# A change to a kernel

A Trainium2 kernel in raw Bass. Each change is traced through the code before it is run; then its result is given, and at the end why.

## The inputs

From the reference program:

~~~python
D_MODEL = 1024
BATCH = 1
SEQ = 512
DEPTH = 2
HEAD_DIM = 64
N_TOK_HEADS = 12
N_KV_HEADS = 3
GQA_GROUP = N_TOK_HEADS // N_KV_HEADS
N_MEM_HEADS = 4
N_MEM = 256
Q_W = N_TOK_HEADS * HEAD_DIM
KV_W = N_KV_HEADS * HEAD_DIM
QM_W = N_MEM_HEADS * HEAD_DIM
IN_W = Q_W + 2 * KV_W + QM_W
MIX_WIDTH = Q_W + QM_W
D_FF = -(-8 * D_MODEL // (3 * 256)) * 256
N_MIXERS = 3
BLOCK = 128
A_RADIUS = 128
C_GROUPS = ((128, 1), (512, 4), (2048, 16))
ROPE_THETA = 500000.0
ROPE_DIMS = HEAD_DIM // 4
AXIAL_THETA = 10000.0
GRID_W = 64
EPS = 1e-6
N_A = (DEPTH + 2) // N_MIXERS
N_B = (DEPTH + 1) // N_MIXERS
ATTN_SCALE = HEAD_DIM ** -0.5
DEPTH_2 = 1
RW_HEADS = 8
RW_HEAD_DIM = 64
RW_DIM = RW_HEADS * RW_HEAD_DIM
W_LORA = 64
A_LORA = 64
G_LORA = 128
GN_EPS = 64e-5
MLA_HEADS = 8
QK_NOPE = 64
QK_ROPE = 32
V_HEAD = 64
Q_LORA = 384
KV_LORA = 256
ROPE_THETA_2 = 10000.0
Q_BLOCK = 128
N_GROUPS = 4
EXPERTS_PER_GROUP = 8
N_EXPERTS = N_GROUPS * EXPERTS_PER_GROUP
TOP_K = 2
D_EXPERT = 256
def setup_inputs(seed=0):
    out = dict(first_inputs(seed))
    for name, value in second_inputs(seed + 1).items():
        if name != "x":
            out[name + "_2"] = value
    return out
def setup_inputs(seed=0):
    import zlib
    import numpy as np
    out = dict(_drawn_inputs(seed))
    spreads = {}
    factors = {'mem_norm_g': 2.865,
     'attn_sink': 8.0,
     'qk_norm_g': 7.762,
     'g_ffn_post': 2.87,
     'mix_norm_g_2': 5.446,
     'rw_w_up_2': 27.824,
     'rw_a0_2': 5.454,
     'rw_k_k_2': 24.824,
     'rw_k_a_2': 3.383,
     'rw_gn_w_2': 46.59,
     'rw_gn_b_2': 55.077,
     'mla_g_qa_2': 8.0,
     'mla_g_kva_2': 7.623,
     'ffn_norm_g_2': 14.521,
     'moe_b_group_2': 38.606,
     'moe_b_router_2': 44.701,
     'final_norm_g_2': 7.788}
    for name, (base, spread) in spreads.items():
        noise = np.random.default_rng([zlib.crc32(name.encode()), seed]).standard_normal(out[name].shape)
        drawn = base * np.exp(spread * noise) if base else spread * noise
        out[name] = __import__('jax').numpy.asarray(drawn.astype(out[name].dtype))
    for name, factor in factors.items():
        out[name] = (out[name] * factor).astype(out[name].dtype)
    return out
~~~

## The kernel

This version passes the check below. Parts that the changes do not touch are left out, as marked.

~~~python
from contextlib import ExitStack, nullcontext
import numpy as np
import concourse.bass as bass
from concourse import mybir
F32 = mybir.dt.float32
I32 = mybir.dt.int32
F32R = mybir.dt.float32r
U32 = mybir.dt.uint32
ALU = mybir.AluOpType
ACT = mybir.ActivationFunctionType
AX = mybir.AxisListType.X
P = 128
# ... lines 13 to 22 left out
def const_table():
    parts, at = [], [0]
    def put(name, a):
        a = np.asarray(a, np.float32)
        if a.ndim == 1:
            a = np.broadcast_to(a[None, :], (P, a.shape[0]))
# ... lines 29 to 34 left out
    put("ident", np.eye(P))
# ... lines 36 to 49 left out
    up = lambda n: (sc // (2 * n) == tc // (2 * n)) & (sc % (2 * n) < n) & (tc % (2 * n) >= n)
# ... lines 51 to 85 left out
    last = None
class Mark:
    counting = True
    def __init__(self, sem, by, step=1):
        self.sem, self.by, self.step, self.n, self.at = sem, by, step, 0, {}
    def up(self, *name):
        self.n += self.step
        self.at[name] = self.n
        self.by.last = (self.sem, self.n)
        return self.sem, self.step
# ... lines 96 to 98 left out
def build(nc, I, out, hn_scr, y_scr, x_scr, consts):
    with ExitStack() as ctx:
        marks = []
        def mark(name, by, step=1):
            marks.append(Mark(ctx.enter_context(nc.semaphore(name)), by, step))
            return marks[-1]
        pe, vec, act, pool, queue = [Order() for _ in range(5)]
# ... lines 106 to 109 left out
        def place(name, col, n, dt=F32):
            assert 0 <= col and col + n <= AR_N, (name, col, n)
            if dt == F32:
                return arena[:, col:col + n]
            return nc.alloc_sbuf_tensor_at(name, [P, n], dt, offset=arena_at + 4 * col)[:, :]
        def both(name, col, n):
            return place(name, col, n), place(name + "r", col, n, F32R)
# ... lines 117 to 119 left out
        Xf = place("X", 0, 4096)
# ... lines 121 to 125 left out
        C = place("C", top, NCONST)
        k_ = lambda n: C[:, CONST[n][0]:CONST[n][1]]
        ident = k_("ident")
        g0 = -(-(top + NCONST) // 8) * 8
        GC = place("GC", g0, 104)[:, 0:103]
# ... lines 131 to 136 left out
        st = place("st", st0, 900)
        stp = [0]
        def small(n):
            stp[0] += n
            assert stp[0] <= 900
            return st[:, stp[0] - n:stp[0]]
        U0 = -(-(st0 + 900) // 8) * 8
        T16f, T16r = both("T16", U0, 4096)
        T16 = i4(T16f)
        PBf = place("PB", U0 + 16384, 4096)
        PB = PBf.rearrange("p (b h n) -> p b h n", b=2, h=4)
        PB2 = place("PB2", U0 + 19456, 1024)
        HL = [place(f"HL{x}", U0 + 20480 + 768 * x, 768) for x in range(2)]
        KMS = place("KMS", U0 + 22016, 2048, F32R).rearrange("p (v h m) -> p v h m", v=2, h=4)
        VM = place("VM", U0 + 24064, 512).rearrange("p (k m) -> p k m", k=2)
        MEMT = place("MEMT", U0 + 24576, 2048).rearrange("p (k m) -> p k m", k=8)
        ROW, ROWr = both("ROW", U0 + 26624, 1024)
        KMH = place("KMH", U0 + 27648, 512)
        GR = place("GR", U0 + 20480, P)[0:103, :]
        WH = [both("WH0", U0 + 15360, 4096), both("WH1", U0 + 20480, 4096)]
        ZW = both("ZW", U0 + 24576, 2048)
        FTc = [both(f"FT{q}", U0 + 4096 + 4096 * q, 4096 if q < 2 else 3072) for q in range(3)]
        def at(name, col, n):
            assert col + n <= 27648, name
            return place(name, U0 + col, n)
        sink, qkg, rb = small(12), small(128), small(36)
        rw = small(288).rearrange("p (k n) -> p k n", n=36)
        posi, nhalf, nsink = small(4), small(8), small(12)
        eps6 = 1e-6
        seat, freed = {}, [None] * 8
        class Turn:
            def __init__(self, ids):
                self.ids, self.n = list(ids), 0
        allb, mainb, sideb = Turn(range(8)), Turn(range(6)), Turn((6, 7))
        def bank(e, key, by, step, of=allb):
            b = of.ids[of.n % len(of.ids)]
            of.n += 1
            if freed[b] is not None:
                e.wait_ge(*freed[b][0][freed[b][1]])
            freed[b] = (by, step)
            key = key if isinstance(key, tuple) else (key,)
            assert key not in seat or not Mark.counting, key
            seat[key] = b
            return ps[b]
        held = lambda *key: ps[seat.get(key, 0) if Mark.counting else seat[key]]
        def mm(e, o, l, r, start, stop):
            return e.matmul(o, l, r, start=start, stop=stop, skip_group_check=True)
# ... lines 184 to 187 left out
        def tr(e, o, i):
            n = i.shape[0]
            return e.transpose(o, i, ident[0:n, 0:n])
# ... lines 191 to 263 left out
        MEMI, XSC = i4(PBf), i4(place("XSC", U0 + 9728, 4096))
# ... lines 265 to 286 left out
        def v_norm_turned(e, tag, i):
            src, nt, D_, scr, g, dst = NORMS[tag]
            for k0 in range(0, D_ // P, 4):
# ... lines 290 to 292 left out
                e.tensor_tensor(dst[:, k0:k0 + n, i * P:(i + 1) * P], iv, g[:, k0:k0 + n].unsqueeze(2).broadcast_to((P, n, P)),
# ... lines 294 to 319 left out
        def a_split(e, hi, view, *name):
            e.wait_ge(*v_half[name])
            e.activation(view(hi[1]), view(hi[0]), ACT.Copy).then_inc(*a_half.up(*name))
# ... lines 323 to 340 left out
        KM = place("KM", U0 + 15872, 512).rearrange("p (i m) -> p i m", i=2)
        def p_mkv_bank(e, l, i, between=lambda k: None):
# ... lines 343 to 345 left out
            for k in range(8):
                between(k)
                t = mm(e, bk, MEMT[:, k, i * P:(i + 1) * P], w[:, k, :], k == 0, k == 7)
            t.then_inc(*p_mkv.up("mkv", l, i))
            slot_done[MKV(l)] = (p_mkv, ("mkv", l, 1))
        def a_mkv_bank(e, l, i):
            e.wait_ge(*p_mkv["mkv", l, i])
            bk = held("mkv", l, i)
            e.activation(KM[:, i, :], bk[:, 0:256], ACT.Copy).then_inc(*a_mkv.up("km", l, i))
            e.activation(VM[:, i, :], bk[:, 256:512], ACT.Copy).then_inc(*a_mkv.up("vm", l, i))
        def v_mkv_split(e, l, i, hp):
# ... lines 357 to 360 left out
            o4 = KMH.rearrange("p (v h r d) -> p v h r d", v=2, h=2, r=2)
# ... lines 362 to 368 left out
        def p_mkv_turn(e, l, i, hp):
            bk = bank(e, ("kms", l, i, hp), a_mkv, ("kms", l, i, hp))
            e.wait_ge(*v_mkv["split", l, i, hp])
            for x in range(4):
                t = tr(e, bk[:, x * P:(x + 1) * P], KMH[:, x * P:(x + 1) * P])
            t.then_inc(*p_mkv.up("kms", l, i, hp))
        def a_mkv_turn(e, l, i, hp):
            e.wait_ge(*p_mkv["kms", l, i, hp])
            e.activation(KMS[:, :, 2 * hp:2 * hp + 2, i * P:(i + 1) * P], held("kms", l, i, hp).rearrange(
                "p (v h q) -> p v h q", v=2, h=2), ACT.Copy).then_inc(*a_mkv.up("kms", l, i, hp))
        p_qkv, v_qkv, a_qkv = mark("qkv_bank", pe), mark("qkv_step", vec), mark("qkv_moved", act)
        QKV = place("QKV", U0 + 4096, 5632).rearrange("p (i n) -> p i n", i=NT)
        TM = place("TM", U0 + 14848, 1024)
        QST = place("QST", U0 + 9728, 4096, F32R).rearrange("p (b h t) -> p b h t", b=2, h=4)
        KST = place("KST", U0 + 13824, 2048, F32R).rearrange("p (b v t) -> p b v t", b=2, v=2)
# ... lines 384 to 386 left out
        def p_qkv_bank(e, l, i, c):
# ... lines 388 to 390 left out
            for k in range(8):
                t = mm(e, bk[:, 0:n], HT[:, k, i * P:(i + 1) * P], w[:, k, :], k == 0, k == 7)
# ... lines 393 to 492 left out
        def a_qkv_bank(e, l, i, c):
            c0, n = CHUNKS[c]
            e.wait_ge(*p_qkv["qkv", l, i, c])
            e.activation(QKV[:, i, c0:c0 + n], held("qkv", l, i, c)[:, 0:n], ACT.Copy).then_inc(*a_qkv.up("out", l, i, c))
# ... lines 497 to 510 left out
        def v_rope_first(e):
# ... lines 512 to 517 left out
            cb = k_("cosp").rearrange("p (i c) -> p i c", i=NT).unsqueeze(2).broadcast_to((P, NT, 15, 8))
            sb_ = k_("sinp").rearrange("p (i c) -> p i c", i=NT).unsqueeze(2).broadcast_to((P, NT, 15, 8))
            v_rotate(e, v_qkv, x1, x2, x1, x2, cb, sb_, TM[:, 0:480].rearrange("p (i h c) -> p i h c", i=NT, c=8),
                     TM[:, 480:960].rearrange("p (i h c) -> p i h c", i=NT, c=8), "ready", 0)
        def v_head_norm(e, i):
# ... lines 523 to 535 left out
            e.tensor_tensor(H, H, rs.unsqueeze(2).broadcast_to((P, 15, 64)), ALU.mult).then_inc(*v_qkv.up("h", i))
            e.wait_ge(*vec.last)
            e.tensor_tensor(H[:, 0:12, :], H[:, 0:12, :], qkg[:, 0:64].unsqueeze(1).broadcast_to((P, 12, 64)),
                            ALU.mult).then_inc(*v_qkv.up("hq", i))
            e.tensor_tensor(H[:, 12:15, :], H[:, 12:15, :], qkg[:, 64:128].unsqueeze(1).broadcast_to((P, 3, 64)),
# ... lines 541 to 544 left out
            v_rotate(e, v_qkv, G5[:, :, :, 0, :], G5[:, :, :, 1, :], G5[:, :, :, 0, :], G5[:, :, :, 1, :],
                     cx.unsqueeze(1).broadcast_to((P, 15, 2, 16)), sx.unsqueeze(1).broadcast_to((P, 15, 2, 16)),
# ... lines 547 to 552 left out
        p_att, v_att, a_att = mark("att_bank", pe), mark("att_step", vec), mark("att_moved", act)
        AST = [[small(4) for _ in range(5)] for _ in range(2)]
        PTB = T16f.rearrange("p (b k n) -> p b k n", b=2, k=4)
        PTC = at("PTC", 24064, 2048).rearrange("p (k n) -> p k n", k=4)
        def unit(l, g, i):
            u = dict(name=(l, g, i), b=i % 2, scale=SCALE, mask=None, sink=None)
            qs, gb = slice(i * P, (i + 1) * P), g % 2
            if l == 2:
                n = (i + 1) * P
                u.update(n=n, scale=float(MSCALE), mask=k_("causal")[:, 512 - n:512], pt=PTC, o=YMT[:, 2 * g:2 * g + 2, qs],
                         qk=lambda h: [(QTh[0:96, h, qs], KTh[0:96, h, 0:n])],
                         pv=lambda h, k: VV[:, k, 4 * g + h, :], own=True)
                return u
            u.update(pt=PTB[:, u["b"]], o=HT[:, 2 * g:2 * g + 2, qs])
            if g == 3:
                u.update(n=256, qk=lambda h: [(QST[:, gb, h, qs], KMS[:, v, h, :]) for v in range(2)],
                         pv=lambda h, k: VM[:, k, 64 * h:64 * h + 64], own=True)
# ... lines 570 to 572 left out
            u.update(n=(k1 - k0) * P, qk=lambda h: [(QST[:, gb, h, qs], KST[:, gb, v, ks]) for v in range(2)],
                     pv=lambda h, k: QKV[:, k0 + k, 960 + 64 * g:1024 + 64 * g], own=False)
# ... lines 575 to 580 left out
        def before(units, n, gap):
            return units[n - gap] if n >= gap else None
        def p_scores(e, u):
            for h in range(4):
                by = (v_att, ("max", u["name"], h)) if u["mask"] is not None else (a_att, ("exp", u["name"], h))
                bk = bank(e, ("s", u["name"], h), *by)
                pairs = u["qk"](h)
                for z, (l_, r_) in enumerate(pairs):
                    t = mm(e, bk[:, 0:u["n"]], l_, r_, z == 0, z == len(pairs) - 1)
                t.then_inc(*p_att.up("s", u["name"], h))
        def v_maxima(e, u, old):
            mS, ngm, den, rden, ske = AST[u["b"]]
            n, b = u["n"], u["b"]
            if old:
                e.wait_ge(*p_att["turned", old])
            for h in range(4):
                bk = held("s", u["name"], h)
                e.wait_ge(*p_att["s", u["name"], h])
                if u["mask"] is not None:
                    e.tensor_tensor_reduce(PB[:, b, h, 0:n], bk[:, 0:n], u["mask"], 1.0, -3.0e38, ALU.add, ALU.max,
                                           mS[:, h:h + 1]).then_inc(*v_att.up("max", u["name"], h))
                else:
                    e.tensor_reduce(mS[:, h:h + 1], bk[:, 0:n], AX, ALU.max).then_inc(*v_att.up("max", u["name"], h))
            e.wait_ge(*vec.last)
            if u["sink"] is not None:
                e.scalar_tensor_tensor(ngm, mS, -u["scale"], nsink[:, u["sink"]], ALU.mult, ALU.min).then_inc(
                    *v_att.up("ngm", u["name"]))
                e.wait_ge(*vec.last)
                e.tensor_tensor(ske, ngm, sink[:, u["sink"]], ALU.add).then_inc(*v_att.up("m", u["name"]))
            else:
                e.tensor_scalar(ngm, mS, -u["scale"], None, ALU.mult).then_inc(*v_att.up("m", u["name"]))
        def a_exps(e, u, old):
            mS, ngm, den, rden, ske = AST[u["b"]]
            n, b = u["n"], u["b"]
            if old:
                e.wait_ge(*p_att["turned", old])
            e.wait_ge(*v_att["m", u["name"]])
            for h in range(4):
                src = PB[:, b, h, 0:n] if u["mask"] is not None else held("s", u["name"], h)[:, 0:n]
                e.activation(PB[:, b, h, 0:n], src, ACT.Exp, bias=ngm[:, h:h + 1], scale=u["scale"],
                             accum_out=den[:, h:h + 1]).then_inc(*a_att.up("exp", u["name"], h))
            if u["sink"] is not None:
# ... lines 623 to 643 stand in the diff
        def turned(u, k):
            return p_att[("turned", u["name"]) if k == u["n"] // P - 1 else ("t", u["name"], k)]
        def a_turns(e, u, old):
# ... lines 647 to 667 stand in the diff
            if u["own"]:
                for h in range(4):
# ... lines 670 to 683 stand in the diff
            bk = bank(e, ("q", l, g, i), a_att, ("q", l, g, i))
            e.wait_ge(*v_att["ql", l, g, i])
            for h in range(4):
                t = tr(e, bk[:, h * P:(h + 1) * P], hl[:, h * P:(h + 1) * P])
            t.then_inc(*p_att.up("q", l, g, i))
            if g < 3:
                bk = bank(e, ("k", l, g, i), a_att, ("k", l, g, i))
                e.wait_ge(*v_att["kl", l, g, i])
                for v in range(2):
                    t = tr(e, bk[:, v * P:(v + 1) * P], hl[:, 512 + v * P:640 + v * P])
                t.then_inc(*p_att.up("k", l, g, i))
        def hl_before(l, g, i):
            if i >= 2:
                return p_att[("k" if g < 3 else "q"), l, g, i - 2]
            return p_att["k", l, g - 1, i + 2] if g else None
        def v_prepare(e, l, g, i):
# ... lines 700 to 705 left out
            e.tensor_scalar(o4[:, :, 0, :].bitcast(I32), q4.bitcast(I32), -4096, None, ALU.bitwise_and).then_inc(
                *v_att.up("qh", l, g, i))
            e.wait_ge(*vec.last)
            e.tensor_tensor(o4[:, :, 1, :], q4, o4[:, :, 0, :], ALU.subtract).then_inc(*v_att.up("ql", l, g, i))
            if g < 3:
                k2 = QKV[:, i, 768 + 64 * g:832 + 64 * g].unsqueeze(1).broadcast_to((P, 2, 64))
                kv = hl[:, 512:768].rearrange("p (v r d) -> p v r d", v=2, r=2)
                e.tensor_scalar(kv[:, 0].bitcast(I32), k2.bitcast(I32), -4096, None, ALU.bitwise_and).then_inc(
                    *v_att.up("kh", l, g, i))
                e.wait_ge(*vec.last)
                e.tensor_tensor(kv[:, 1], k2, kv[:, 0], ALU.subtract).then_inc(*v_att.up("kl", l, g, i))
        def a_prepare(e, l, g, i):
            gb = g % 2
            if g >= 2:
                e.wait_ge(*p_att["s", (l, g - 2, 3), 3])
            e.wait_ge(*p_att["q", l, g, i])
            e.activation(QST[:, gb, :, i * P:(i + 1) * P], held("q", l, g, i).rearrange("p (h q) -> p h q", h=4),
                         ACT.Copy).then_inc(*a_att.up("q", l, g, i))
            if g < 3:
                e.wait_ge(*p_att["k", l, g, i])
                e.activation(KST[:, gb, :, i * P:(i + 1) * P], held("k", l, g, i)[:, 0:256].rearrange(
                    "p (v q) -> p v q", v=2), ACT.Copy).then_inc(*a_att.up("k", l, g, i))
        def prepared_before(n):
            g = n // 4
            return [(g + 1, i) for i in ((0,), (1,) if g else (0, 1), (2, 3), ())[n % 4]] if g < 3 else []
        MEM_AT = {3: (1, 0), 6: (1, 1)}
        def made_ready(e, l, n, prepare, memory):
            for g, i in prepared_before(n):
                prepare(e, l, g, i)
            if n in MEM_AT:
                memory(e, l, *MEM_AT[n])
        def p_attention(e, l, names):
            us = [unit(*n) for n in names]
            for n in range(2):
                if n and l < 2:
                    made_ready(e, l, n, p_prepare, p_mkv_turn)
                p_scores(e, us[n])
            for n, u in enumerate(us):
                p_turns(e, u)
                if n + 2 < len(us):
                    if l < 2:
                        made_ready(e, l, n + 2, p_prepare, p_mkv_turn)
                        if (n + 2) % 4 == 0:
                            g = (n + 2) // 4
                            e.wait_ge(*a_att["k" if g < 3 else "q", l, g, 3])
                            if g == 3:
                                e.wait_ge(*a_mkv["kms", l, 1, 1])
                    p_scores(e, us[n + 2])
                p_values(e, u)
        def v_attention(e, l, names, olds=None):
            us = [unit(*n) for n in names]
            v_maxima(e, us[0], None)
            if l < 2:
                made_ready(e, l, 1, v_prepare, v_mkv_split)
            for n, u in enumerate(us):
                v_divide(e, u)
                if n + 1 < len(us):
                    v_maxima(e, us[n + 1], before(names, n + 1, 2))
                if n:
                    v_out(e, us[n - 1])
                v_turns(e, u, before(names, n, 1 if l == 2 else 2))
                if n + 2 < len(us) and l < 2:
                    made_ready(e, l, n + 2, v_prepare, v_mkv_split)
            v_out(e, us[-1])
        def a_attention(e, l, names):
            us = [unit(*n) for n in names]
            a_exps(e, us[0], None)
            if l < 2:
                made_ready(e, l, 1, a_prepare, a_mkv_turn)
            for n, u in enumerate(us):
                if n + 1 < len(us):
                    a_exps(e, us[n + 1], before(names, n + 1, 2))
                a_turns(e, u, before(names, n, 1 if l == 2 else 2))
                if n + 2 < len(us) and l < 2:
                    made_ready(e, l, n + 2, a_prepare, a_mkv_turn)
        p_post, v_post, a_post = mark("post_bank", pe), mark("post_step", vec), mark("post_squared", act)
        MS_H, MS, RS, MS2, RS2 = small(8), small(4), small(4), small(4), small(4)
        OB = [place(f"OB{i}", U0 + 8192 + i * D, D) for i in range(NT)]
        XS = [place(f"XS{i}", U0 + 4096 + i * D, D) for i in range(NT)]
        JB, WT = place("JB", U0 + 12288, D), place("WT", U0 + 18432, D)
        ZH, ZL = both("ZH", U0 + 7168, 4096), both("ZL", U0 + 11264, 4096)
        POST = {}
        for l in range(2):
            POST["wo", l] = dict(o=lambda i: OB[i], junk=lambda i: JB, scr=lambda i: XS[i], g=gcol("g_ffn_pre", l),
                                 split=((T16f, T16r), (HTf, HTr)))
            POST["dn", l] = dict(o=lambda i: T16[:, i], junk=lambda i: T16[:, i], scr=lambda i: PB2 if i % 2 else WT,
                                 g=gcol("g_mix_pre", 1) if l == 0 else gcol("mix_norm_g_2"),
                                 split=(ZH, ZL) if l else None)
        def p_post_turn(e, tag, i, of=allb):
            scr = POST[tag]["scr"](i)
            for q in range(2):
# ... lines 797 to 812 left out
        def v_post_out(e, tag, i, q):
            g = POST[tag]["g"]
            e.wait_ge(*p_post[(*tag, "T", i, q)])
            e.tensor_tensor(HT[:, 4 * q:4 * q + 4, i * P:(i + 1) * P], k4(held(tag, "T", i, q)),
                            g[:, 4 * q:4 * q + 4].unsqueeze(2).broadcast_to((P, 4, P)), ALU.mult).then_inc(
# ... lines 818 to 863 left out
        def a_post_step(e, tag, i):
# ... lines 865 to 870 left out
            if i and z["split"]:
                hi = z["split"][0]
                for x in ((), (), (0, 1, 2), (3,))[i - 1] if tag == ("dn", 1) else (i - 1,):
                    e.wait_ge(*v_half[(*tag, x)])
                    e.activation(tile_of(x)(hi[1]), tile_of(x)(hi[0]), ACT.Copy).then_inc(*a_half.up(*tag, x))
# ... lines 876 to 881 left out
        def p_wo(e, l):
            tag = ("wo", l)
            e.wait_ge(*v_att["o", (l, 3, 3)])
            for i in range(NT):
                for h in range(2):
# ... lines 887 to 890 left out
                    for k in range(8):
                        t = mm(e, bk, HT[:, k, i * P:(i + 1) * P], w[:, k, :], k == 0, k == 7)
# ... lines 893 to 916 left out
        TMPG = [place(f"TG{q}", U0 + 19456 + 512 * q, 512) for q in range(2)]
# ... lines 918 to 920 left out
        def p_gate_bank(e, l, c, q, j, ts=slice(0, 512)):
            wv = halves(GUJ(l, c))
            by = (v_gu, ("t1" if j == 0 else "t2", l, c, q))
            bk = bank(e, ("gu", l, c, q, j), *by) if ts.start == 0 else held("gu", l, c, q, j)
# ... lines 925 to 1072 left out
        ZI = place("ZI", 2560, 1026).rearrange("p (b t) -> p b t", t=513)
# ... lines 1074 to 1130 left out
        def a_columns(e):
            first = a_rows(e, 0)
            seen = 0
            for s4, (c0, nc_) in enumerate(ZC):
                for q in range(nc_):
# ... lines 1136 to 1144 left out
                    e.activation(ZI[:, c % 2, 1:513], held("z", c), ACT.Copy).then_inc(*a_z.up("zi", c))
# ... lines 1146 to 1162 left out
        for q, base_ in enumerate((place("SET0", 0, 2560), at("SET1", 7168, 2560))):
            SETS.append((v4(base_[:, 0:1024]), base_[:, 1024:1536], base_[:, 1536:2048], base_[:, 2048:2560], small(8)))
        y_, yc, q_ = [place(n, 2560 + 512 * q, 512) for q, n in enumerate(("yv", "yc", "yq"))]
# ... lines 1166 to 1181 left out
        C1 = -0.5 * float(np.exp(-0.5))
# ... lines 1183 to 1191 left out
        over_rows = lambda ap: ap.unsqueeze(2).broadcast_to((P, 8, 64))
        by_head = lambda ap: ap.rearrange("p (i n) -> p i n", n=64)
        def p_by_token(e, name, src, sel, by, step):
            bk = bank(e, name, by, step, sideb)
            for m in range(4):
                t = mm(e, bk[:, 2 * m:2 * m + 2], src[:, m * P:(m + 1) * P], SEL[sel], True, True)
            t.then_inc(*p_rw.up(*name))
        def p_to_rows(e, name, src, by, step):
            bk = bank(e, name, by, step, sideb)
            for m in range(4):
                t = mm(e, bk[:, m * P:(m + 1) * P], src[:, m * P:(m + 1) * P], ident, True, True)
            t.then_inc(*p_rw.up(*name))
        def p_rows(e, j):
# ... lines 1205 to 1209 left out
            mm(e, bk, wu[:, cs], Z[0:64, 12, :], True, True).then_inc(*p_rw.up("w", j))
            bk = bank(e, ("a", j), a_rw, ("a", j), sideb)
            mm(e, bk, au[:, cs], Z[64:128, 12, :], True, True).then_inc(*p_rw.up("a", j))
# ... lines 1213 to 1221 left out
            mm(e, bk, k_("bones"), T1, True, True).then_inc(*p_rw.up("bon", j))
            yield from (12, 13)
        def a_rows(e, j):
# ... lines 1225 to 1232 left out
            e.activation(T5, k0_, ACT.Copy, scale=gcol("rw_k_k_2")[:, js]).then_inc(*a_rw.up("kk1", j))
# ... lines 1234 to 1279 left out
            e.scalar_tensor_tensor(ARt[:, :, 0:128], v4(T0), -1.0, v4(T5), ALU.mult, ALU.mult).then_inc(*v_rw.up("at", j))
# ... lines 1281 to 1297 left out
        def p_gate(e, j, of):
            bk = bank(e, ("gate", j), v_rw, ("yr", j), of)
            mm(e, bk, gu[:, j * P:(j + 1) * P], Z[:, 13, :], True, True).then_inc(*p_rw.up("gate", j))
        def p_group_norm(e, j):
            e.wait_ge(*v_rw["y", j, 1])
            bk = bank(e, ("mean", j), v_rw, ("yc", j), sideb)
            mm(e, bk, k_("bmean"), y_, True, True).then_inc(*p_rw.up("mean", j))
# ... lines 1305 to 1346 left out
        def p_front(e, j):
# ... lines 1348 to 1351 left out
            for mp in range(2):
                bks = [bank(e, ("gm", j, mp, hh), v_rw, ("gm", j, mp, hh), mainb) for hh in range(2)]
                for m in (2 * mp, 2 * mp + 1):
                    for x, L in ((0, BH), (128, KH)):
                        for cc, cr in enumerate(SIDES):
                            for hh, hs in enumerate(SIDES):
                                o0 = m % 2 * 256 + x
                                t = mm(e, bks[hh][cr, o0:o0 + 128].rearrange("p (x n) -> p x n", x=2), of_chunk(L, m, cc)[hs],
# ... lines 1360 to 1363 left out
            for m in range(4):
                for cc, cr in enumerate(SIDES):
                    for hh, hs in enumerate(SIDES):
                        t = mm(e, bks[hh][cr, m * 64:m * 64 + 64], ARt[hs, m, 64 * cc:64 * cc + 64], of_chunk(BH, m, cc)[hs],
# ... lines 1368 to 1380 left out
            for it in range(8):
                m, hh, hs = item(it)
                for cr in SIDES:
                    t = mm(e, bk[cr, it * 64:it * 64 + 64], GM[cr, it, 128:192], Vt[cr, m, hs], True, True)
            t.then_inc(*p_rw.up("us", j))
            yield
        def a_front(e, j):
# ... lines 1388 to 1390 left out
            for x, dst in enumerate((VT[j % 2], Kt, Bt)):
                e.wait_ge(*p_rw["T", j, x])
                e.activation(dst, v4(held("T", j, x)), ACT.Copy).then_inc(*a_rw.up("T", j, x))
# ... lines 1394 to 1396 left out
            e.activation(AU.rearrange("p (h m) n -> p m h n", h=2)[:, :, :, 0:64], halves_of(held("T", j, 3)), ACT.Copy).then_inc(
# ... lines 1398 to 1400 left out
            e.activation(AU[:, :, 64:128], i8(held("us", j)), ACT.Copy).then_inc(*a_rw.up("us", j))
            yield
        def v_front(e, j):
# ... lines 1404 to 1406 left out
            for mp in range(2):
                e.wait_ge(*p_rw["gm", j, mp])
                for hh in range(2):
                    e.tensor_tensor(GM[:, 4 * hh + 2 * mp:4 * hh + 2 * mp + 2, :],
                                    held("gm", j, mp, hh).rearrange("p (i n) -> p i n", i=2),
                                    k_("mgram").unsqueeze(1).broadcast_to((P, 2, 256)), ALU.mult).then_inc(
# ... lines 1413 to 1417 left out
            for hh in range(2):
                e.tensor_tensor(XX[:, 4 * hh:4 * hh + 4, 0:64], held("low", j, hh)[:, 0:256].rearrange("p (m n) -> p m n", m=4),
                                k_("low1").unsqueeze(1).broadcast_to((P, 4, 64)), ALU.mult).then_inc(*v_rw.up("low", j, hh))
            e.wait_ge(*v_rw["gm", j, 1, 1])
            e.tensor_tensor(XX[:, :, 64:128], GM[:, :, 0:64], k_("up1").unsqueeze(1).broadcast_to((P, 8, 64)), ALU.mult).then_inc(
# ... lines 1423 to 1425 left out
            e.tensor_tensor(XX.rearrange("p i (x n) -> p i x n", x=2), XX.rearrange("p i (x n) -> p i x n", x=2),
                            k_("ident64").unsqueeze(1).unsqueeze(1).broadcast_to((P, 8, 2, 64)), ALU.add).then_inc(
# ... lines 1428 to 1430 left out
        def p_middle(e, j):
            GM, Vt = GMS[j % 2], VT[j % 2]
            for lv, n in enumerate(LEVELS):
                x = lv % 2
                e.wait_ge(*g_rw["lm", j, lv])
                for q in range(2):
                    bk = bank(e, ("t1", j, lv, q), a_rw, ("t1", j, lv, q), mainb)
                    e.wait_ge(*(v_rw["x", j, lv - 1, q] if lv else v_rw["x0", j]))
                    for r in range(4):
                        it = 4 * q + r
                        for cr in SIDES:
                            t = mm(e, bk[cr, r * 64:r * 64 + 64], LM[x][cr, it, :], XX[cr, it, 0:64], True, True)
                    t.then_inc(*p_rw.up("t1", j, lv, q))
                    yield
                for q in range(2):
                    bk = bank(e, ("x", j, lv, q), v_rw, ("x", j, lv, q), mainb)
                    e.wait_ge(*a_rw["t1", j, lv, q])
                    for r in range(4):
                        it = 4 * q + r
                        if n < 32:
                            for cr in SIDES:
                                mm(e, bk[cr, r * P:r * P + 64], XX[cr, it, 64:128], T1b[cr, it, :], True, True)
                        for cr in SIDES:
                            t = mm(e, bk[cr, r * P + 64:r * P + 128], T1b[cr, it, :], XX[cr, it, 64:128], True, True)
# ... lines 1455 to 1457 left out
            for q in range(2):
                bk = bank(e, ("pp", j, q), a_rw, ("pp", j, q), mainb)
                e.wait_ge(*v_rw["x", j, 4, q])
                for r in range(4):
                    it = 4 * q + r
                    for cr in SIDES:
                        t = mm(e, bk[cr, r * P:r * P + 128], XX[cr, it, 64:128], AU[cr, it, :], True, True)
# ... lines 1465 to 1468 left out
            for two in pairs:
                for cc, cr in enumerate(SIDES):
                    for it in two:
                        m, hh, hs = item(it)
                        t = mm(e, fb[cc][hs, m * 64:m * 64 + 64], PP[cr, it, 0:64], Bt[cr, m, hs], True, True)
# ... lines 1474 to 1476 left out
            for two in pairs:
                for cc, cr in enumerate(SIDES):
                    for it in two:
                        m, hh, hs = item(it)
                        mm(e, eb_[cc][hs, m * 64:m * 64 + 64], Bt[cr, m, hs], PP[cr, it, 64:128], True, False)
                for cc, cr in enumerate(SIDES):
                    for it in two:
                        m, hh, hs = item(it)
                        t = mm(e, eb_[cc][hs, m * 64:m * 64 + 64], Kt[cr, m, hs], Vt[cr, m, hs], False, True)
            t.then_inc(*p_rw.up("e", j))
            qb = [bank(e, ("q2", j, cc), v_rw, ("q2", j, cc), mainb) for cc in range(2)]
            for two in pairs:
                for cc, cr in enumerate(SIDES):
                    for it in two:
                        m, hh, hs = item(it)
                        t = mm(e, qb[cc][hs, m * 64:m * 64 + 64], PP[cr, it, 0:64], GM[cr, it, 64:128], True, True)
            t.then_inc(*p_rw.up("q2", j))
            yb = [bank(e, ("out", j, cc), v_rw, ("y", j, cc), sideb) for cc in range(2)]
            for two in pairs:
                for cc, cr in enumerate(SIDES):
                    for it in two:
                        m, hh, hs = item(it)
                        mm(e, yb[cc][hs, m * 64:m * 64 + 64], PP[cr, it, 64:128], GM[cr, it, 64:128], m == 0, False)
                for cc, cr in enumerate(SIDES):
                    for it in two:
                        m, hh, hs = item(it)
                        mm(e, yb[cc][hs, m * 64:m * 64 + 64], Vt[cr, m, hs], GM[cr, it, 192:256], False, False)
            yield
        def a_middle(e, j):
            for lv in range(5):
                for q in range(2):
                    e.wait_ge(*p_rw["t1", j, lv, q])
                    e.activation(T1b[:, 4 * q:4 * q + 4, :], held("t1", j, lv, q)[:, 0:256].rearrange("p (i n) -> p i n", i=4),
                                 ACT.Copy).then_inc(*a_rw.up("t1", j, lv, q))
# ... lines 1511 to 1513 left out
            for q in range(2):
                e.wait_ge(*p_rw["pp", j, q])
                e.activation(PP[:, 4 * q:4 * q + 4, :], v4(held("pp", j, q)), ACT.Copy).then_inc(*a_rw.up("pp", j, q))
# ... lines 1517 to 1519 left out
        def v_middle(e, j):
# ... lines 1521 to 1534 left out
            for cc in range(2):
                e.tensor_tensor(by_half(Fm, cc), m4(held("f", j, cc)), k_("ident64").unsqueeze(1).broadcast_to((P, 4, 64)),
# ... lines 1537 to 1539 left out
            for cc in range(2):
                e.tensor_tensor(by_half(Ec, cc), m4(held("e", j, cc)),
                                Wc.rearrange("p (m c) -> p m c", c=2)[:, :, cc:cc + 1].broadcast_to((P, 4, 64)),
# ... lines 1543 to 1550 left out
        def p_scan(e, j):
# ... lines 1552 to 1555 left out
            for c in range(1, 7):
                bk = bank(e, ("st", j, c), v_rw, ("st", j, c), of)
                e.wait_ge(*v_rw["st", j, c - 1])
                for hh in range(2):
                    hs = slice(64 * hh, 64 * hh + 64)
                    t = mm(e, bk[hs, 0:64], Fm[hs, c * 64:c * 64 + 64], Sst[hs, c * 64:c * 64 + 64], True, True)
# ... lines 1562 to 1565 left out
            for two in pairs:
                for cc, cr in enumerate(SIDES):
                    for it in two:
                        m, hh, hs = item(it)
                        c = 2 * m + cc
                        if c:
                            t = mm(e, held("out", j, cc)[hs, m * 64:m * 64 + 64], Sst[hs, c * 64:c * 64 + 64], Q2[hs, m, cr],
# ... lines 1573 to 1624 left out
        VV = at("VV", 22016, 2048).rearrange("p (i h d) -> p i h d", i=4, h=8)
# ... lines 1626 to 1678 left out
        def a_latent(e, other):
# ... lines 1680 to 1682 left out
            for name, dst, n in (("cq", CQ, 384), ("ck", CK, 288)):
                for i in range(NT):
                    if i % 2 == 0:
                        e.wait_ge(*p_la[name, i])
                        e.activation(dst[:, i, :], held(name, i)[:, 0:n], ACT.Copy).then_inc(*a_la.up(name, i))
# ... lines 1688 to 1695 left out
            for i in range(NT):
                e.wait_ge(*p_la["qu", i, 0])
                e.activation(QS[:, i, 0:4, :], held("qu", i, 0)[:, 0:384].rearrange("p (h d) -> p h d", h=4),
                             ACT.Copy).then_inc(*a_la.up("qu", i, 0))
            for i in range(NT):
                for h in range(2):
                    e.wait_ge(*p_la["kv", i, h])
                    b4 = held("kv", i, h).rearrange("p (h d) -> p h d", h=4)
                    e.activation(KF[:, i, 4 * h:4 * h + 4, 0:64], b4[:, :, 0:64], ACT.Copy).then_inc(*a_la.up("k", i, h))
                    e.activation(VV[:, i, 4 * h:4 * h + 4, :], b4[:, :, 64:128], ACT.Copy).then_inc(*a_la.up("v", i, h))
            for q in range(4):
                a_split(e, GX, chunk(1024 * q), "gx", q)
            for g in range(2):
                for s, dst in ((0, QTh), (1, KTh)):
                    for h in (0, 2):
                        e.wait_ge(*p_la["hT", g, s, h])
                        e.activation(dst[0:96, h, :], held("hT", g, s, h)[0:96, :], ACT.Copy).then_inc(
                            *a_la.up("hT", g, s, h))
                a_attention(e, 2, order_of(2, g))
        def v_latent(e, other):
# ... lines 1716 to 1773 left out
            e.tensor_copy(KF[:, :, :, 64:96], CK[:, :, 256:288].unsqueeze(2).broadcast_to((P, 4, 8, 32))).then_inc(*v_la.up("kf"))
# ... lines 1775 to 1786 left out
        def p_branches(e):
            hh = (k3(GX[1]), k3(HTr))
            e.wait_ge(*v_rw["yr", 3])
            e.wait_ge(*v_att["o", (2, 1, 3)])
# ... lines 1791 to 1852 left out
        def v_hn_turn(e, i):
            fng = gcol("ffn_norm_g_2")
            for q in range(2):
                e.wait_ge(*p_ou["hn", i, q])
                e.tensor_tensor(HT[:, 4 * q:4 * q + 4, i * P:(i + 1) * P], k4(held("hn", i, q)),
                                fng[:, 4 * q:4 * q + 4].unsqueeze(2).broadcast_to((P, 4, P)), ALU.mult).then_inc(
# ... lines 1859 to 1981 left out
            e.tensor_tensor(MM_[:, i, :], OH[:, 0, i, :], OH[:, 1, i, :], ALU.add).then_inc(*v_ro.up("both", i))
        def p_router(e):
# ... lines 1984 to 1992 left out
            for n in range(8):
                x = n % 2
                e.wait_ge(*v_ro["ohb", n])
                mm(e, bk[:, 0:NB], OHP[x], OHB[x], n == 0, n == 7).then_inc(*p_ro.up("idx", n))
# ... lines 1997 to 2003 left out
        def v_router(e):
# ... lines 2005 to 2012 left out
            two = lambda ap: ap.unsqueeze(1).broadcast_to((P, 2, 4, 32))
# ... lines 2014 to 2019 left out
            e.tensor_tensor(TQ, OH, two(POS), ALU.mult).then_inc(*m)
# ... lines 2021 to 2072 left out
            e.tensor_tensor(XB3, XEND[0:1, :].unsqueeze(1).broadcast_to((1, NX, 32)),
                            k_("iota")[0:1, 0:NX].unsqueeze(2).broadcast_to((1, NX, 32)), ALU.is_le).then_inc(*v_ro.up("xb"))
# ... lines 2075 to 2158 left out
        def v_expert_x(e, n):
            for hf in range(2):
                e.wait_ge(*p_mo["xT", n, hf])
                e.tensor_tensor(XTm[n % 2][:, 4 * hf:4 * hf + 4, :], k4(held("xT", n, hf)),
                                fg[:, 4 * hf:4 * hf + 4].unsqueeze(2).broadcast_to((P, 4, P)), ALU.mult).then_inc(
# ... lines 2164 to 2200 left out
        def a_expert_down(e, n):
            e.wait_ge(*p_mo["aT", n])
            e.activation(AT_[n % 2], held("aT", n)[:, 0:256].rearrange("p (k t) -> p k t", k=2), ACT.Copy).then_inc(
# ... lines 2204 to 2207 left out
            e.activation(YB[n % 2][:, 0:512], held("y", n, 0), ACT.Copy).then_inc(*a_mo.up("y", n, 0))
# ... lines 2209 to 2242 left out
                    e.sem_inc(m.sem, m.at.get(("last",), 0) - m.at["first",])
# ... lines 2244 to 2279 left out
        def sync(e):
            for i in range(NT):
                e.dma_start(X[:, i], I["x"][0, i * P:(i + 1) * P, :]).then_inc(*d_x[i].up("all"))
            e.dma_start(C[:, 0:P], consts[:, 0:P]).then_inc(*d_first.up("ident"))
# ... lines 2284 to 2337 left out
        def tensor(e):
            e.wait_ge(*d_first["gains"])
            tr(e, bank(e, "gc", v_norm, ("gc",))[:, 0:16], GR[0:16]).then_inc(*p_norm.up("gc"))
            for l in range(2):
                p_qkv_second(e) if l else p_qkv_first(e)
                e.wait_ge(*a_att["k", l, 0, 3])
# ... lines 2344 to 2469 left out
~~~

## The check

Each version is built for the chip and then run in the instruction-level simulator with its race detector on. The run must end, and the outputs must be finite and agree with the reference within bounds. A version can fail by a data race, a semaphore race, a deadlock, NaN or inf, wrong values, a read of memory that it has not written, or a refusal by the build. The simulator fills memory that was never written with NaN and refuses most reads of bytes that still belong to an earlier tile.

## Change 1, to the kernel above

~~~diff
--- before.py
+++ after.py
@@ -623,21 +623,16 @@
                 e.activation(ske, ske, ACT.Exp).then_inc(*a_att.up("exp", u["name"], 3))
         def v_divide(e, u):
             mS, ngm, den, rden, ske = AST[u["b"]]
-            n, b = u["n"], u["b"]
             e.wait_ge(*a_att["exp", u["name"], 3])
             if u["sink"] is not None:
                 e.tensor_tensor(den, den, ske, ALU.add).then_inc(*v_att.up("den", u["name"]))
                 e.wait_ge(*vec.last)
             e.reciprocal(rden, den).then_inc(*v_att.up("rden", u["name"]))
-            e.wait_ge(*vec.last)
-            for h in range(4):
-                ph = PB[:, b, h, 0:n]
-                e.tensor_scalar(ph, ph, rden[:, h:h + 1], None, ALU.mult).then_inc(*v_att.up("p", u["name"], h))
+        on_vec = lambda k: k % 2 == 1
         def p_turns(e, u):
-            e.wait_ge(*v_att["p", u["name"], 3])
+            e.wait_ge(*a_att["exp", u["name"], 3])
             for k in range(u["n"] // P):
-                by = (v_att if k == 1 else a_att, ("pt", u["name"], k))
-                bk = bank(e, ("t", u["name"], k), *by)
+                bk = bank(e, ("t", u["name"], k), v_att if on_vec(k) else a_att, ("pt", u["name"], k))
                 for x, h in enumerate((0, 2, 1, 3)):
                     t = tr(e, bk[:, x * P:(x + 1) * P], PB[:, u["b"], h, k * P:(k + 1) * P])
                 t.then_inc(*(p_att.up("turned", u["name"]) if k == u["n"] // P - 1 else p_att.up("t", u["name"], k)))
@@ -647,21 +642,28 @@
             if old:
                 e.wait_ge(*p_att["pv", old])
             for k in range(u["n"] // P):
-                if k != 1:
+                if not on_vec(k):
                     e.wait_ge(*turned(u, k))
                     e.activation(u["pt"][:, k, :], held("t", u["name"], k), ACT.Copy).then_inc(*a_att.up("pt", u["name"], k))
         def v_turns(e, u, old):
-            if u["n"] > P:
-                if old:
-                    e.wait_ge(*p_att["pv", old])
-                e.wait_ge(*turned(u, 1))
-                e.tensor_copy(u["pt"][:, 1, :], held("t", u["name"], 1)).then_inc(*v_att.up("pt", u["name"], 1))
+            if old and u["n"] > P:
+                e.wait_ge(*p_att["pv", old])
+            for k in range(u["n"] // P):
+                if on_vec(k):
+                    e.wait_ge(*turned(u, k))
+                    e.tensor_copy(u["pt"][:, k, :], held("t", u["name"], k)).then_inc(*v_att.up("pt", u["name"], k))
         def p_values(e, u):
             bk = bank(e, ("o", u["name"]), v_att, ("o", u["name"]))
             nk = u["n"] // P
+            rden = AST[u["b"]][3]
+            e.wait_ge(*v_att["rden", u["name"]])
+            for h in range(4):
+                r, m = h % 2, h // 2
+                mm(e, bk[64 * r:64 * r + 64, 256 + m * P:256 + (m + 1) * P], rden[:, h:h + 1].broadcast_to((P, 64)), ident,
+                   True, True)
             for k in range(nk):
                 if not u["own"]:
-                    e.wait_ge(*(v_att if k == 1 else a_att)["pt", u["name"], k])
+                    e.wait_ge(*(v_att if on_vec(k) else a_att)["pt", u["name"], k])
                     for r in range(2):
                         t = mm(e, bk[64 * r:64 * r + 64, 0:256], u["pv"](0, k), u["pt"][:, k, 256 * r:256 * r + 256],
                                k == 0, k == nk - 1)
@@ -670,14 +672,14 @@
                     r, m = h % 2, h // 2
                     for k in range(nk):
                         if h == 0:
-                            e.wait_ge(*(v_att if k == 1 else a_att)["pt", u["name"], k])
+                            e.wait_ge(*(v_att if on_vec(k) else a_att)["pt", u["name"], k])
                         t = mm(e, bk[64 * r:64 * r + 64, m * P:(m + 1) * P], u["pv"](h, k),
                                u["pt"][:, k, (2 * r + m) * P:(2 * r + m + 1) * P], k == 0, k == nk - 1)
             t.then_inc(*p_att.up("pv", u["name"]))
         def v_out(e, u):
             e.wait_ge(*p_att["pv", u["name"]])
-            e.tensor_copy(u["o"], held("o", u["name"])[:, 0:256].rearrange("p (m q) -> p m q", m=2)).then_inc(
-                *v_att.up("o", u["name"]))
+            two = held("o", u["name"]).rearrange("p (x m q) -> p x m q", x=2, m=2)
+            e.tensor_tensor(u["o"], two[:, 0], two[:, 1], ALU.mult).then_inc(*v_att.up("o", u["name"]))
         evac_q = lambda l, g, i: ("q", l, g, i)
         def p_prepare(e, l, g, i):
             hl = HL[i % 2]
~~~

### Trace

1. The hunks, in order.
 - `v_divide`: drops the four in-place `tensor_scalar` on `PB[:, b, h, 0:n]` and the `vec.last` wait before them; the `("p", name, h)` increments of `v_att` go. `on_vec` (odd k) is new.
 - `p_turns`: waits on `a_att["exp", name, 3]` instead of `v_att["p", name, 3]`; odd k banks are freed by `v_att`.
 - `a_turns`, `v_turns`: the copy of k = 3 moves from ScalarE to VectorE.
 - `p_values`: waits for `rden`; four matmuls write columns 256 to 511 of the "o" bank. The `pt` waits follow `on_vec`.
 - `v_out`: `tensor_copy` becomes a `tensor_tensor` of the two halves of the "o" bank.

2. Removed `p` increments: does any printed line still wait for `("p", ...)`? The only printed waiter was `p_turns`, and it is changed. `Mark.up` counts, so later names of `v_att` take new values consistently.

3. PB, first trip. `a_exps` writes `PB[:, b, h, 0:n]` for h = 0..3 and increments `a_att`. With a sink, `("exp", name, 3)` is re-registered by the `ske` activation, one count later, which also covers h = 3. TensorE's transposes then read PB after that count. The next writer of the same b is unit n+2: `v_maxima` and `a_exps` both run `e.wait_ge(*p_att["turned", old])` with old two units back. No VectorE reader or writer of PB remains between exp and turn. Closed.

4. `den`, since the removed block used to stand between. Can `a_exps` of unit 2 overwrite `den` of unit 0 before `v_divide` of unit 0 reads it? "turned" of unit 0 no longer implies the division. `a_exps` also runs `e.wait_ge(*v_att["m", u["name"]])`, and VectorE's order is divide 0, maxima 1, turns 0, divide 1, maxima 2. The "m" count for unit 2 includes the "rden" increment of unit 0, so the reciprocal has completed. That wait closes it. `ske` and `ngm` are rewritten by `v_maxima` in the same stream, after division 0; its waits on the `exp` count and `vec.last` cover their readers.

5. `rden`, a moved read. The writer is `e.reciprocal(rden, den).then_inc(*v_att.up("rden", ...))`; the reader is TensorE after `e.wait_ge(*v_att["rden", u["name"]])`. Index 3 of `mS, ngm, den, rden, ske` is `rden`, so `AST[u["b"]][3]` names the right tile. Next writer: division of unit n+2. VectorE performs `v_out(us[n])` in loop n+1, waiting for `p_att["pv", n]`, before `v_divide` in loop n+2. The "pv" increment sits on a later matmul, and the Trainium skill's TensorE page states that matmuls complete in program order. At the end of a sequence `v_out(us[-1])` gives the same order. Closed.

6. The four new matmuls. The stationary operand is `rden[:, h:h + 1]` broadcast to [128, 64], the moving operand `ident` [128, 128], the output [64, 128]: out[d, q] = rden[q]. For h = 0, 1, 2, 3, (r, m) = (0,0), (1,0), (0,1), (1,1). Columns are 256..383 for m = 0 and 384..511 for m = 1; 512 fp32 fill the 2 KiB bank and no more.

7. Does `start` of the value matmuls destroy the reciprocals? Their first matmul clears bits over the whole bank × the two quadrants of r. The PSUM page says that only bits are cleared, not data, and the reciprocal columns are never accumulated into again. In the `own` path, h = 2 starts after h = 0 has finished its k loop, so clearing h = 0's bits harms nothing either. Closed.

8. Layout of the product. In the non-own path pt column blocks are heads (0, 2, 1, 3), so r = 0 takes heads 0 and 2 into m = 0 and 1; the own path uses the same (r, m). The reciprocal of head h lies at partitions 64r and block m of x = 1. `two[:, 0]`, `two[:, 1]` and `u["o"]` are all [128, 2, 128]. The arithmetic is as intended: unnormalised exponentials are at most 1 under the maximum, and division after the product is equivalent.

9. k = 3 on VectorE, a widest unit of 512. Banks by the `allb` turn, ignoring preparation: scores 0 → 0..3, scores 1 → 4..7, turns 0 → 0..3, scores 2 → 4..7, values 0 → 0, turns 1 → 1..4. Bank 4 in turns 1 needs max or exp of unit 2. VectorE runs maxima 2 before turns 1, and ScalarE runs exps 2 before turns 1. Values 0 needs rden 0 and pt of unit 0: division 0 and turns 0 precede `v_out` 0. Bank 3 in turns 1 is freed by `v_att["pt", 0, 3]`, issued in turns 0. No cycle appears; the wait on rden adds only an earlier VectorE event.

10. pt reuse: `v_turns` keeps `e.wait_ge(*p_att["pv", old])` for n > 128, before both k = 1 and k = 3; for n = 128 there is no odd k. `p_values` waits `v_att` for k = 1, 3 and `a_att` for k = 0, 2, matching the copiers. Closed.

11. `v_out` operands: `two = held("o", u["name"]).rearrange(...)` is a view of `ps[b]`, a PSUM bank. `e.tensor_tensor(u["o"], two[:, 0], two[:, 1], ALU.mult)` therefore takes two tensor inputs from PSUM. Is this legal on VectorE? The Trainium skill's "PSUM — Partial Sum Buffer" says a VectorE instruction may take at most one tensor input from PSUM; given two, the second reads as zeros with no error on the chip. A `[P, 1]` pointer scalar is exempt, but this input is [128, 2, 128]. The other printed PSUM products pair one bank with an SBUF operand, such as `k_("mgram")` or `g[...]`. On silicon the product would be zero for every attention output. Neither line lies in an untouched part: every unit passes through this call.

12. How it shows: the operand breaks a stated hardware rule at a static address, visible when the instruction is built. Whether the builder, or only the result, reports it is not in the printed lines; the Trainium skill does not say that the build refuses. A refusal would be met before any value; otherwise zeros give finite wrong attention. A simulator that reads both inputs plainly would let it through.

13. Weighing. The ordering of den, rden, PB and pt closes, and the bank turn shows no cycle. The one fault is the two-PSUM-input `tensor_tensor`, present on every schedule. A refusal when the kernel is built is the likeliest first report, with wrong values next; a pass remains possible only if the rule is not enforced or modelled.

Verdict before the run: the build refuses it (chance of passing: 27 in 100).

### Result

The version was refused by the build.

~~~text
AssertionError: tensor_tensor: in0 and in1 cannot both be in PSUM; an instruction reads at most one non-scalar input from PSUM (copy one to SBUF first)
  line 2444, in build: block.vector(vector)
  line 2368, in vector: v_attention(e, l, order_of(l))
  line 767, in v_attention: v_out(e, us[n - 1])
  line 682, in v_out: e.tensor_tensor(u["o"], two[:, 0], two[:, 1], ALU.mult).then_inc(*v_att.up("o", u["name"]))
~~~

## Trying a fix

Step 11 found this fault: the message's `in0 and in1 cannot both be in PSUM` names line 682, where `two[:, 0]` and `two[:, 1]` share one bank. One factor must reach SBUF first; `u["o"]` already has the right place and shape.

~~~diff
--- before.py
+++ after.py
@@ -680,5 +680,7 @@
             e.wait_ge(*p_att["pv", u["name"]])
             two = held("o", u["name"]).rearrange("p (x m q) -> p x m q", x=2, m=2)
-            e.tensor_tensor(u["o"], two[:, 0], two[:, 1], ALU.mult).then_inc(*v_att.up("o", u["name"]))
+            e.tensor_copy(u["o"], two[:, 0]).then_inc(*v_att.up("sum", u["name"]))
+            e.wait_ge(*vec.last)
+            e.tensor_tensor(u["o"], u["o"], two[:, 1], ALU.mult).then_inc(*v_att.up("o", u["name"]))
         evac_q = lambda l, g, i: ("q", l, g, i)
         def p_prepare(e, l, g, i):
~~~

The copy has one PSUM input and the product has one SBUF and one PSUM input. The wait on `vec.last` orders the in-place product after the copy, and both readers of `u["o"]` and the bank's next user still wait for the later "o" count. No SBUF space is added. The risk left is a fault the refusal hid, such as the broadcast stationary operand `rden[:, h:h + 1]`, or a left-out dtype of `YMT`. Neither looks likely. Chance of passing: 82 in 100.

The patched version passed the check.

The run confirms that one PSUM input per instruction satisfies the build, and that the broadcast `rden` operand and the in-place product give values within bounds; the patched version was not run on a chip. The patch cures the fault, keeps the move of the division, and adds one VectorE instruction and one wait per unit. The forecast's doubt about the dtype of `YMT` was a guess at left-out lines. ScalarE could make the copy instead, with VectorE waiting for its count before the product; that form was not run.

## Why change 1 failed

The deciding rule is that a VectorE instruction reads at most one non-scalar input from PSUM; the build asserts it, and the PSUM page states the same limit. Before the change `v_out` was protected by its form: a `tensor_copy` has a single tensor input, and the division had already been applied to `PB` in SBUF, with `rden[:, h:h + 1]` as a per-partition scalar.

On a chip. The build refuses this version, so no program exists and nothing reaches a chip.

The trace in hindsight. Step 11 decided it, by resolving `held` to a PSUM bank and citing the one-PSUM-input limit. Steps 12 and 13 left open whether the builder enforces the rule; the message settles that it does. The bank order in step 9 was walked "ignoring preparation", so it covered part of the turn. The refused build tested none of the orderings closed in steps 3 to 10; the patched version ran them all together, with preparation included, and passed. The "o" bank's columns, 4 × 128 = 512 fp32, agree with step 6.

To carry over. When a change folds a VectorE copy out of PSUM into a two-input operation, trace each non-scalar input to its memory: at most one may be in PSUM, even when both are halves of one bank.
